# A change to a kernel

A Trainium2 kernel in raw Bass. Each change is traced through the code before it is run; then its result is given, and at the end why.

## The inputs

From the reference program:

~~~python
D_MODEL = 1024
BATCH = 1
SEQ = 256
DEPTH = 2
HEAD_DIM = 64
N_BRANCH = 4
BRANCH_WIDTH = D_MODEL // N_BRANCH
N_META = 16
BLOCK = 128
N_FRONT_PAD = BLOCK - N_META
SB_HEADS = BRANCH_WIDTH // HEAD_DIM
GLA_HEADS = BRANCH_WIDTH // HEAD_DIM
GLA_DK = HEAD_DIM // 2
GLA_DV = HEAD_DIM
GLA_LOW_RANK = 16
GLA_GATE_NORMALIZER = 16.0
ML_HEADS = BRANCH_WIDTH // HEAD_DIM
ML_DH = HEAD_DIM
CONV_WIDTH = 4
RET_HEADS = BRANCH_WIDTH // HEAD_DIM
RET_DH = HEAD_DIM
D_FF = -(-8 * D_MODEL // (3 * 256)) * 256
ROPE_BASE = 10000.0
NORM_EPS = 1e-6
IN_SPLIT_SIZES = (
    BRANCH_WIDTH, BRANCH_WIDTH, BRANCH_WIDTH,
    GLA_HEADS * GLA_DK, GLA_HEADS * GLA_DK, GLA_HEADS * GLA_DV,
    GLA_HEADS * GLA_DV, GLA_LOW_RANK,
    2 * BRANCH_WIDTH, BRANCH_WIDTH, ML_HEADS, ML_HEADS, BRANCH_WIDTH,
    BRANCH_WIDTH, BRANCH_WIDTH, BRANCH_WIDTH, BRANCH_WIDTH,
    N_BRANCH * D_MODEL,
)
IN_WIDTH = sum(IN_SPLIT_SIZES)
kernel_name = "hybrid_sb_gla_mlstm_retnet_block"
def setup_inputs(seed: int = 0) -> dict:
    key = jax.random.key(seed)
    ks = jax.random.split(key, 24)
    def nrm(k, shape, scale):
        return jax.random.normal(k, shape, F32) * scale
    def gain(k, shape):
        return 1.0 + 0.02 * jax.random.normal(k, shape, F32)
    return {
        'x': nrm(ks[0], (BATCH, SEQ, D_MODEL), 1.0),
        'meta_tokens': nrm(ks[1], (N_META, D_MODEL), 1.0),
        'norm_mix_pre': gain(ks[2], (DEPTH, D_MODEL)),
        'norm_mix_post': gain(ks[3], (DEPTH, D_MODEL)),
        'norm_ffn_pre': gain(ks[4], (DEPTH, D_MODEL)),
        'norm_ffn_post': gain(ks[5], (DEPTH, D_MODEL)),
        'w_in': nrm(ks[6], (DEPTH, D_MODEL, IN_WIDTH), D_MODEL ** -0.5),
        'gla_w_gate_up': nrm(ks[7], (DEPTH, GLA_LOW_RANK, GLA_HEADS * GLA_DK), GLA_LOW_RANK ** -0.5),
        'gla_b_gate': nrm(ks[8], (DEPTH, GLA_HEADS * GLA_DK), 0.1),
        'gla_norm': gain(ks[9], (DEPTH, GLA_HEADS * GLA_DV)),
        'ml_conv': nrm(ks[10], (DEPTH, CONV_WIDTH, 2 * BRANCH_WIDTH), CONV_WIDTH ** -0.5),
        'ml_b_i': nrm(ks[11], (DEPTH, ML_HEADS), 0.1),
        'ml_b_f': jnp.linspace(3.0, 6.0, ML_HEADS, dtype=F32)[None, :] + nrm(ks[12], (DEPTH, ML_HEADS), 0.1),
        'ml_norm': gain(ks[13], (DEPTH, BRANCH_WIDTH)),
        'ret_norm': gain(ks[14], (DEPTH, BRANCH_WIDTH)),
        'w_branch': nrm(ks[15], (DEPTH, N_BRANCH, BRANCH_WIDTH, D_MODEL), BRANCH_WIDTH ** -0.5),
        'b_merge': nrm(ks[16], (DEPTH, N_BRANCH, D_MODEL), 0.1),
        'w_out': nrm(ks[17], (DEPTH, D_MODEL, D_MODEL), D_MODEL ** -0.5),
        'ffn_w_gate': nrm(ks[18], (DEPTH, D_MODEL, D_FF), D_MODEL ** -0.5),
        'ffn_w_up': nrm(ks[19], (DEPTH, D_MODEL, D_FF), D_MODEL ** -0.5),
        'ffn_w_down': nrm(ks[20], (DEPTH, D_FF, D_MODEL), D_FF ** -0.5),
    }
def setup_inputs(seed=0):
    import zlib
    import numpy as np
    out = dict(_drawn_inputs(seed))
    spreads = {}
    factors = {'norm_ffn_post': 2.962,
     'gla_norm': 16.744,
     'ml_b_i': 64.0,
     'ml_norm': 18.404,
     'ret_norm': 18.164}
    for name, (base, spread) in spreads.items():
        noise = np.random.default_rng([zlib.crc32(name.encode()), seed]).standard_normal(out[name].shape)
        drawn = base * np.exp(spread * noise) if base else spread * noise
        out[name] = __import__('jax').numpy.asarray(drawn.astype(out[name].dtype))
    for name, factor in factors.items():
        out[name] = (out[name] * factor).astype(out[name].dtype)
    return out
~~~

## The kernel

This version passes the check below. Parts that the changes do not touch are left out, as marked.

~~~python
import itertools
from contextlib import ExitStack
import numpy as np
import concourse.bass as bass
from concourse import mybir
F32 = mybir.dt.float32
F32R = mybir.dt.float32r
ALU = mybir.AluOpType
ACT = mybir.ActivationFunctionType
ds = bass.ds
P = 128
D = 1024
KT = D // P
DEPTH = 2
META = 16
SEQ = 256
T = META + SEQ
HEADS = 4
HD = 64
DFF = 2816
FT = DFF // P
EPS = 1e-6
GLA_NORMALIZER = 16.0
NEG = -1e30
KB1, KB2 = META, META + P
SCW = 3 * P
# ... lines 27 to 30 left out
R_MIXPRE, R_MIXPOST, R_FFNPRE, R_FFNPOST, R_BGATE, R_GLAN, R_MLN, R_RETN, R_CONV, R_BMERGE = (
    0, 8, 16, 24, 32, 33, 35, 37, 39, 55)
NPAR = 87
# ... lines 34 to 38 left out
MIX_NO = {name: n for n, (name, _, _) in enumerate(MIX)}
TILES_OF = {"small": 1, "two": 2}
TURNS = ("mv", "gv", "rv", "sbv")
# ... lines 42 to 60 stand in the diff
    c["ident"][:] = np.eye(P)
    c["mean"][:] = 1.0 / D
    c["negtri"][:] = -(p[:, None] >= p[None, :]).astype(float)
    c["negones"][:] = -1
    c["eps"][:] = EPS
    r, head = p % 32, p // 32
# ... lines 67 to 70 left out
    q0 = np.arange(T)[None, :]
# ... lines 72 to 77 left out
    for h in range(HEADS):
        c["decay"][:, h * SCW:(h + 1) * SCW] = np.where(le, np.exp(log_gamma[h] * (q - p[:, None])), 0) / 8
    c["decay0"][:] = np.where(le0, np.exp(log_gamma[head][:, None] * (q0 - r[:, None])), 0) / 8
    half = HD // 2
    freq = (10000.0 ** (-np.arange(half, dtype=np.float32) / half)).astype(np.float32)
# ... lines 83 to 98 stand in the diff
           ("group", "gr"), ("load_tables", 1), ("conv", 0), ("group", "rg"), ("load_tables", 2), ("conv", 1), ("group", "gqk"),
           ("conv", 2), ("group", "rq"), ("conv", 3), ("group", "rk"), ("conv_silu",),
           ("group", "mv"), ("rot", 0), ("rot", 1),
# ... lines 102 to 135 left out
BEHIND = {
# ... lines 137 to 148 left out
    13: [("values", 2, 1), ("ret_scores0",), ("ret_scores", 0)],
    14: [("ret_scores", 1)],
# ... lines 151 to 162 stand in the diff
    29: [("branch", 3)],
    30: [("branch", 4)],
# ... lines 165 to 168 left out
def logit_place(j):
    pair, n = divmod(j // 2, 4)
# ... lines 171 to 175 left out
ROUND_AHEAD = 4
REST_AHEAD = 3
WARM_START, WARM_FIRST, WARM_NORM, WARM_PRE = 8, 4, 4, 3
RING, NORM_BANK = (0, 1, 2, 3), 5
# ... lines 180 to 184 left out
def plan_tiles():
    first, signal, place = [], [], []
# ... lines 187 to 205 left out
        turn = itertools.cycle(RING[:2])
# ... lines 207 to 238 left out
def build(nc, x, meta_tokens, norm_mix_pre, norm_mix_post, norm_ffn_pre, norm_ffn_post, w_in, gla_w_gate_up,
          gla_b_gate, gla_norm, ml_conv, ml_b_i, ml_b_f, ml_norm, ret_norm, w_branch, b_merge, w_out,
          ffn_w_gate, ffn_w_up, ffn_w_down, consts, out):
    TILE, SIGNAL, PLACE, TILE_OUT = plan_tiles()
    with ExitStack() as ctx:
        def sb(name, shape, dt=F32):
            return ctx.enter_context(nc.sbuf_tensor(name, shape, dt))
        def sem(name):
            return ctx.enter_context(nc.semaphore(name))
# ... lines 248 to 253 left out
        xh = sb("xh", [P, KT, T], F32R)
        xl = sb("xl", [P, KT, T], F32R)
        const = sb("const", [P, CONST_W])
        par = sb("par", [P, DEPTH, NPAR])
# ... lines 258 to 264 stand in the diff
        cut = {}
        at = 0
        for n, w in CONSTS:
            cut[n] = const[:, at:at + w]
            at += w
        def c3(name, n):
            return cut[name].rearrange("p (a b) -> p a b", a=n)
        def region(name, words):
            return ctx.enter_context(nc.sbuf_tensor(name, [P, words], F32))
# ... lines 274 to 299 left out
        M = dict(zip([n for n, _ in mix_spec], made))
        conv_at = b0 + sum(room(s) for _, s in mix_spec[:4])
        made, end = tenants(conv_at, [(n, s, F32) for n, s in gla_spec])
        M.update(zip([n for n, _ in gla_spec], made))
        assert end <= conv_at + 4 * 4 * (T + 3)
        (yh,), e1 = tenants(b0, [("yh", [P, 8, T], F32R)])
        (yl,), _ = tenants(e1, [("yl", [P, 8, T], F32R)])
# ... lines 307 to 314 left out
        (osq,), _ = tenants(b0, [("osq", [P, 6, T], F32)])
        (prows,), _ = tenants(b0, [("prows", [NPAR, DEPTH, P], F32)])
        (otok,), _ = tenants(b0, [("otok", [P, 2, D], F32)])
        banks = ctx.enter_context(nc.psum_tensor("banks", [P, 8, 512], F32))
        sc = [banks[:, 2 + i, :] for i in range(2)]
        ex, k0, e0, ops = (banks[:, 4 + i, :] for i in range(4))
        z_banks = [*sc, ex, e0]
        def meta_values(mix, pair):
# ... lines 323 to 332 stand in the diff
        branch_loaded = [sem(f"branch_loaded{i}") for i in range(2)]
        hi_ready, lo_ready = sem("hi_ready"), sem("lo_ready")
        half_used, tile_done = sem("half_used"), sem("tile_done")
        bank_free = [sem(f"bank_free{i}") for i in range(8)]
        first_loaded, const_loaded, par_loaded, par_late, meta_loaded, misc_set, bias_loaded = (
            sem(n) for n in ("first_loaded", "const_loaded", "par_loaded", "par_late", "meta_loaded", "misc_set", "bias_loaded"))
        x_loaded = [sem(f"x_loaded{i}") for i in range(2)]
        sq_ready = [[sem(f"sq_ready{n}_l{i}") for n in range(4)] for i in range(DEPTH)]
        out_rows, out_stored = sem("out_rows"), sem("out_stored")
        pair_done = sem("pair_done")
# ... lines 343 to 357 stand in the diff
         sb_keep, sb_p, ml_w, o_ready, o_free, den_dve, osq_ready,
         y_step, yh_ready, yl_ready, gates_ready, branch_free,
         half_ready, merge_step, mh_ready, ml_ready, ah_ready, al_ready, turn_ready, turn_free) = (per_layer(n) for n in names)
        G_MIX = [l * GROUPS for l in range(DEPTH)]
        G_LOGIT = [g + len(MIX) for g in G_MIX]
# ... lines 363 to 378 left out
        def bank_of(t):
            return banks[:, PLACE[t][0], :]
# ... lines 381 to 386 left out
        def wait_taken(eng, t, i=0, step=0):
            free, n, per = uses_of(t, step)
            eng.wait_ge(free, n + 1 + i * per)
        def group_tile(l, name):
            return TILE[l][("group", name)]
# ... lines 392 to 394 left out
                    parts[name](l, *which)
        def wait_h(eng, l, n, k):
# ... lines 397 to 402 stand in the diff
        PARAM_ROWS = [(r, src.rearrange("l (a p) -> a l p", p=P)) for r, src in (
            (R_MIXPRE, norm_mix_pre), (R_MIXPOST, norm_mix_post), (R_FFNPRE, norm_ffn_pre), (R_FFNPOST, norm_ffn_post),
# ... lines 405 to 412 left out
        def _(sp):
            def load(g, src, i=0, step=0, nk=KT):
                if g >= 2:
                    sp.wait_ge(hi_ready, 2 * (g - 1) + i * (2 * step))
                    sp.wait_ge(lo_ready, 2 * (g - 1) + i * (2 * step))
# ... lines 418 to 423 stand in the diff
                             x[0].rearrange("(b p) n -> p b n", p=P)[:, :, n * 512:n * 512 + 512]).then_inc(x_loaded[n], 16)
            load_rows(sp, PARAM_ROWS[4:7], par_loaded)
            for l in range(DEPTH):
                g = G_MIX[l]
                for name, c, kind in MIX:
                    if kind == "small":
                        load(g, cols(w_in[l], C_CODE, 32))
                        sp.dma_start(raw[g % 2][:, :, 32:64], cols(w_in[l], C_MI, 32)).then_inc(small_loaded, 16)
# ... lines 432 to 437 stand in the diff
                wo = w_out[l].rearrange("(k p) m -> p k m", p=P)
                wg = ffn_w_gate[l].rearrange("(k p) m -> p k m", p=P)
# ... lines 440 to 461 left out
            for n in range(4):
                half, b = n // 2, n % 2
# ... lines 464 to 468 left out
        def _(pe):
# ... lines 470 to 488 left out
            def features(t, g, c, mh, ml, q0, i=0, step=0):
                wh, wl = use_half(g, c, i, step)
                ps = open_tile(t, i, 2 * step)
                f = half_cols(g, c)
                for k in range(KT):
                    last = product(ps[:, 0:T - q0], wh[:, k, f], wl[:, k, f], mh[:, k, q0:], ml[:, k, q0:],
                                   k == 0, k == KT - 1)
                close_tile(last, t)
# ... lines 497 to 516 left out
            def mean_square(l, n, q0):
                t = TILE[l][f"norm{n}"]
                ps = open_tile(t)
                def tile(k):
                    pe.wait_ge(sq_ready[l][n], k + 1)
                    last = mm(ps[:, 0:T - q0], cut["mean"], sq[:, k, q0:], start=k == 0, stop=k == KT - 1)
# ... lines 523 to 533 left out
            def mean_square_first():
                t = TILE[0]["norm0"]
                ps = open_tile(t)
                pe.wait_ge(ss_ready, 10)
                mm(ps[:, 0:META], cut["mean"][0:META, :], sq[0:META, 0, 0:META], start=True, stop=True)
                for b, at in enumerate((KB1, KB2)):
                    for n in range(2):
                        last = mm(ps[:, at:at + P], cut["mean"], sq[:, 1 + 2 * b + n, 0:P], start=n == 0, stop=n == 1)
                close_tile(last, t)
            def first(l):
                g, t = G_MIX[l], group_tile(l, "small")
                assert MIX_NO["small"] == 0 and MIX_NO["mqk0"] == 1 and group_tile(l, "mqk0") == t + 1
                together([(t, g, 0), (t + 1, g + 1, 0), (t + 2, g + 1, 1)], in_step(FIRST_LAGS[l]), xh, xl, 0,
                         lambda k: pe.wait_ge(xh_ready[l], k + 1), lambda k: pe.wait_ge(xl_ready[l], k + 1))
# ... lines 548 to 554 stand in the diff
                    wait_taken(pe, group_tile(l, name) + j)
                if 0 < n < 3:
                    pe.wait_ge(turn_free[l], 2 * n)
                if n == 3:
                    pe.wait_ge(e0_free[l], 1)
                    wait_taken(pe, group_tile(l, "mqk0") + 1)
                ps, ps0 = turn_banks(name)
                for b, tok in enumerate((KB1, KB2)):
                    for j in range(2):
                        at = 256 * b + P * j
                        last = nc.tensor.transpose(ps[:, at:at + P], M["osb"][:, 2 * mix + j, tok:tok + P], cut["ident"])
                last.then_inc(turn_ready[l], 1)
                for j in range(2):
                    last = nc.tensor.transpose(ps0[0:META, P * j:P * j + P], M["osb"][:, 2 * mix + j, 0:META], cut["ident"])
                last.then_inc(turn_ready[l], 1)
            def gate(l):
                t = TILE[l][("gate",)]
# ... lines 572 to 586 stand in the diff
            def open_scores(l, mix, h):
                j = 4 * mix + h
# ... lines 589 to 595 left out
            def scores0(l, mix, qs, ks):
                d = open_scores0(l, mix)
                for h in range(HEADS):
                    i, rows = h // 2, head_rows[h]
                    last = mm(d[quad[h], 0:T], ks[rows, i, 0:32], qs[rows, i, :], start=True, stop=True)
                last.then_inc(k0_ready[l], 1)
            def scores(l, mix, i, qs, ks):
                dst = [open_scores(l, mix, 2 * i + h) for h in range(2)]
                for h in range(2):
                    mm(dst[h][:, 0:256], ks[head_rows[h], i, KB1:KB2], qs[head_rows[h], i, KB1:], start=True, stop=True)
                for h in range(2):
# ... lines 607 to 613 stand in the diff
                for h in (2 * i, 2 * i + 1):
# ... lines 615 to 620 stand in the diff
                    mm(k0[quad[h], 0:T], cut["negtri0"][quad[h], :], M["pt0"][quad[h], :], start=False, stop=False, skip_group_check=True)
                for h in heads:
                    mm(k0[quad[h], KB1:T], cut["negones"][:, 0:32], keep[:, h, 0:256], start=False, stop=False, skip_group_check=True)
# ... lines 624 to 631 left out
            def gla_scores0(l):
# ... lines 633 to 635 left out
                for h in range(HEADS):
                    mm(d[quad[h], 0:META], M["k00"][quad[h], :], M["q0"][quad[h], :], start=True, stop=True)
                    last = mm(d[quad[h], META:T], M["kr0"][quad[h], 0:32], M["qa"][quad[h], :], start=True, stop=True)
                last.then_inc(k0_ready[l], 1)
            def gla_scores(l, i):
                pe.wait_ge(ex_free[l], HEADS)
                dst = [open_scores(l, GLA, 2 * i + h) for h in range(2)]
                rows = [quad[2 * i + h] for h in range(2)]
# ... lines 644 to 649 left out
            def ml_exponent0(l):
                pe.wait_ge(ml_dve[l], 10)
                pe.wait_ge(e0_free[l], 1)
                for h in range(HEADS):
                    last = mm(e0[quad[h], 0:T], gl[:, 0:32], gr_rows[:, h, :], start=True, stop=True)
                last.then_inc(e0_ready[l], 1)
            def ml_exponent(l, h):
                pe.wait_ge(ex_free[l], HEADS + h)
                mm(ex[:, 0:256], gl[:, KB1:KB2], gr_rows[:, h, KB1:], start=True, stop=True)
                mm(ex[:, 256:SCW], gl[:, KB2:], gr_rows[:, h, KB2:], start=True, stop=True).then_inc(ex_ready[l], 1)
            def wait_p(l, mix, h):
                if mix == SB:
                    pe.wait_ge(sb_p0, l + 1)
                    pe.wait_ge(sb_p[l], h + 1)
                else:
                    pe.wait_ge(k0_free[l], mix + 1)
# ... lines 666 to 678 stand in the diff
                if n:
                    pe.wait_ge(o_free[l], n)
# ... lines 681 to 688 left out
                for h in heads:
                    last = mm(ops[head_rows[h], KB2:T], M["v"][:, 1, mix, h * HD:h * HD + HD], M["pt"][:, h, 256:SCW], start=False, stop=True)
# ... lines 691 to 701 left out
            def ret_scores0(l):
                pe.wait_ge(rot_done[l], 4)
                scores0(l, RET, M["rq"], M["rk"])
# ... lines 705 to 720 stand in the diff
                    pe.wait_ge(spread_free[l], 6)
                    pe.wait_ge(yh_ready[l], 8)
                    pe.wait_ge(yl_ready[l], 8)
                wh, wl = use_half(G_LOGIT[l] + at // 2, at % 2)
                c = at % 2 * P
                for pair in range(2):
# ... lines 727 to 729 left out
                    for n in (2 * pair, 2 * pair + 1):
                        for k in range(2):
                            last = product(branch_banks[j % 3][:, n % 2, 0:T - q0], wh[:, 2 * n + k, c:c + P], wl[:, 2 * n + k, c:c + P],
# ... lines 733 to 739 stand in the diff
                "ml_scores": lambda l, i: scores(l, ML, i, mq, mk), "ml_den": ml_den,
                "ret_scores0": ret_scores0, "ret_scores": lambda l, i: scores(l, RET, i, M["rq"], M["rk"]),
# ... lines 742 to 760 left out
            def down(l):
                q0, g, t = q_start(l), G_DOWN[l], TILE[l]["down"]
                with pe.Fori(0, 2) as i:
                    for j in range(6):
                        n = DOWN_K[j % 3]
                        for c in range(2):
                            wh, wl = use_half(g + j, c, i, 6)
                            tt = t + 2 * (j // 3) + c
# ... lines 769 to 788 left out
                nc.tensor.transpose(ps[:, 0:META], xt[0:META, 0, f], cut["ident"][0:META, 0:META])
                nc.tensor.transpose(ps[:, KB1:KB2], xt[:, 1, f], cut["ident"])
                close_tile(nc.tensor.transpose(ps[:, KB2:T], xt[:, 2, f], cut["ident"]), k)
# ... lines 792 to 795 left out
                close_tile(nc.tensor.transpose(open_tile(t)[:, 0:NPAR], prows[:, l, :], cut["ident"][0:NPAR, 0:NPAR]), t)
# ... lines 797 to 817 left out
                    last = nc.tensor.transpose(ps[:, c * P:c * P + P], hT[:, 4 * half + c, META + b * P:META + b * P + P], cut["ident"])
                close_tile(last, TILE_OUT + n)
        @block.scalar
        def _(act):
# ... lines 822 to 843 left out
            def taken(ins, t):
                ins.then_inc(bank_free[PLACE[t][0]], 1)
# ... lines 846 to 879 left out
            def first(l):
                t, half = group_tile(l, "small"), 2 * G_MIX[l] + ROUND_AHEAD
                wait_tile(act, t)
                taken(fn(M["small"][:], bank_of(t)[:, 0:T], ACT.Identity, bias=ifbias[:, l:l + 1]), t)
                round_half(half + 1)
                for j in range(2):
                    wait_tile(act, t + 1 + j)
# ... lines 887 to 909 stand in the diff
                    elif j:
                        round_half(half)
                        round_half(half + 1)
            def logit(l, j):
# ... lines 914 to 916 left out
                at = n * KT + m
                taken(fn(gates[:, at, q0:], bank_of(t)[:, 0:T - q0], ACT.Sigmoid if j >= SIGMOID_FROM else ACT.Identity,
                         bias=par[:, l, R_BMERGE + at:R_BMERGE + at + 1]), t)
                round_half(2 * G_LOGIT[l] + logit_half(j) + ROUND_AHEAD)
            def mo_sigmoid(l):
                for j in range(2):
                    wait_taken(act, group_tile(l, "mo") + j)
                fn(M["mo"][:], M["mo"][:], ACT.Sigmoid).then_inc(mo_ready, 1)
            def gate_sigmoid(l, n):
                q0, v = q_start(l), gates[:].rearrange("p (n m) t -> p n m t", n=4)
                for j in (8 + 2 * n, 8 + 2 * n + 1) if n < 4 else (18, 19):
                    wait_taken(act, TILE[l][("logit", j)])
                v = v[:, n, 0:4, q0:] if n < 4 else v[:, 0:2, 4:6, q0:]
                fn(v, v, ACT.Sigmoid).then_inc(gates_ready[l], 1)
            def gate(l):
# ... lines 932 to 951 left out
            def gla_exp_(l):
# ... lines 953 to 955 left out
                for dst, src, scale, bias in ((M["qa"], cum[:, KB1:], s, ref[:, 0:1]), (M["qb"], cum[:, KB2:], s, ref[:, 1:2]),
                                              (M["q0"], cum[:, 0:META], s, 0.0), (M["kr0"], cum[:, 0:KB2], -s, ref[:, 2:3]),
# ... lines 958 to 965 stand in the diff
            def sb_soft0(l):
                act.wait_ge(k0_ready[l], 1)
# ... lines 968 to 979 left out
            def ml_w0(l):
                act.wait_ge(e0_free[l], 2)
                fn(M["gwork2"][:], M["gwork"][:], ACT.Exp).then_inc(ml_w[l], 1)
            def ml_w_(l, h):
                act.wait_ge(ex_free[l], HEADS + h + 1)
                if h >= 2:
                    act.wait_ge(sc_free[l], 4 * ML + h - 1)
# ... lines 987 to 1000 stand in the diff
                fn(r, r, ACT.Exp, scale=-0.5).then_inc(hrstd_ready, 1)
            def round_y(l, n):
                fn(yh[:, n, :], M["osb"][:, n, :], ACT.Copy).then_inc(yh_ready[l], 1)
            def y_plain(l):
                for n in range(2):
                    act.wait_ge(o_free[l], n + 1)
                    round_y(l, n)
            def y_rest(l, p):
                act.wait_ge(y_step[l], p + 1)
# ... lines 1010 to 1113 left out
        def _(dve):
# ... lines 1115 to 1125 left out
            def taken(ins, t):
                ins.then_inc(bank_free[PLACE[t][0]], 1)
# ... lines 1128 to 1177 left out
            def first(l):
# ... lines 1179 to 1183 left out
            def group(l, name):
# ... lines 1185 to 1187 left out
            def turn(l, name):
                mix, n = V_OF[name], TURNS.index(name)
                ps, ps0 = turn_banks(name)
                dve.wait_ge(pad_set[l], 5)
                dve.wait_ge(turn_ready[l], 2 * n + 1)
                nc.vector.tensor_copy(M["v"][:, :, mix, :], ps.rearrange("p (b c) -> p b c", b=2)).then_inc(turn_free[l], 1)
                dve.wait_ge(turn_ready[l], 2 * n + 2)
                for h in range(HEADS):
                    ins = nc.vector.tensor_copy(meta_values(mix, h // 2)[quad_real[h], h % 2 * HD:h % 2 * HD + HD], ps0[0:META, h * HD:h * HD + HD])
                ins.then_inc(turn_free[l], 1)
            def logit(l, j):
                rest_of_half(2 * G_LOGIT[l] + logit_half(j) + REST_AHEAD)
# ... lines 1200 to 1211 stand in the diff
                if j == 0:
                    for name in ("mqk0", "mqk1"):
                        for c in range(2):
                            wait_taken(dve, group_tile(l, name) + c)
                    dve.wait_ge(pad_set[l], 3)
                for t in range(4):
                    tap = par[:, l, R_CONV + 4 * j + t:R_CONV + 4 * j + t + 1]
                    src = M["conv_in"][:, t, j:j + T]
# ... lines 1220 to 1236 left out
            def ml_rows(l):
                rows, small = M["rows"], M["small"]
# ... lines 1239 to 1243 left out
                nc.vector.tensor_copy(rows[32:36, 0, :], rows[64:68, 2, :]).then_inc(ml_dve[l], 1)
                dve.wait_ge(ml_dve[l], 3)
                tt(rows[32:36, 1, :], small[32:36, :], rows[32:36, 0, :], ALU.subtract).then_inc(ml_dve[l], 1)
                dve.wait_ge(ml_dve[l], 4)
                scan(rows[32:36, 2, :], rows[32:36, 1, :], rows[32:36, 1, :], 0.0, ALU.max, ALU.max).then_inc(ml_dve[l], 1)
                dve.wait_ge(ml_dve[l], 5)
                nc.vector.tensor_copy(gl[0:4, :], rows[32:36, 1, :]).then_inc(ml_dve[l], 1)
# ... lines 1251 to 1256 stand in the diff
                    dve.wait_ge(gla_exp[l], n + 1)
                    tt(dst[:], dst[:], src[:, c:c + dst.shape[1]], ALU.mult).then_inc(gla_ops[l], 1)
            def wait_spent(l, mix, pair):
                dve.wait_ge(o_ready[l], 2 * (mix - 1) + pair + 1)
            def sb_keep_head(l, h):
                dve.wait_ge(sb_soft[l], 3 * (h + 2))
                stt(M["pt"][:, h, :], z_banks[h][:, 0:SCW], 0.0, M["sb2"][:, h % 2, :], ALU.max, ALU.add).then_inc(sc_free[l], 1)
                dve.wait_ge(sc_free[l], h + 1)
                tt(M["pt"][:, h, :], M["pt"][:, h, :], cut["mask_lt"], ALU.mult).then_inc(sb_keep[l], 1)
            pt, pt0, sa = M["pt"], M["pt0"], M["sa"]
# ... lines 1267 to 1297 left out
            def ml_p0(l):
                dve.wait_ge(k0_ready[l], ML + 1)
                dve.wait_ge(ml_w[l], 1)
                wait_spent(l, ML, 1)
                stt(pt0[:], k0[:, 0:T], ML_SCALE, M["gwork2"][:], ALU.mult, ALU.mult).then_inc(k0_free[l], 1)
            def ml_p(l, h):
                j = 4 * ML + h
                dve.wait_ge(sc_ready[l], j + 1)
                dve.wait_ge(ml_w[l], h + 2)
                wait_spent(l, ML, h // 2)
# ... lines 1308 to 1316 stand in the diff
                tt(pt0[:], k0[:, 0:T], cut["decay0"], ALU.mult).then_inc(k0_free[l], 1)
            def ret_p(l, h):
# ... lines 1319 to 1321 left out
                tt(pt[:, h, :], sc[j % 2][:, 0:SCW], c3("decay", 4)[:, h, :], ALU.mult).then_inc(sc_free[l], 1)
            def head_var(l):
# ... lines 1324 to 1330 stand in the diff
            def y_plain(l):
                rest_of_y(l, 0, 0)
                rest_of_y(l, 1, 1)
            def y_rest(l, p):
# ... lines 1335 to 1341 stand in the diff
                    dve.wait_ge(mo_ready, l + 1)
                tt(osb[:, n, :], osb[:, n, :], M[gate][:, n % 2, :], ALU.mult).then_inc(y_step[l], 1)
                rest_of_y(l, p + 2, n)
            by_branch = gates[:].rearrange("p (n m) t -> p n m t", n=4)
            def rest_of_merged(l, m):
                q0 = q_start(l)
                dve.wait_ge(mh_ready[l], m + 1)
                tt(gathered_l[:, m, q0:], acc[:, m % 2, q0:], gathered_h[:, m, q0:].bitcast(F32), ALU.subtract).then_inc(ml_ready[l], 1)
            def branch(l, m):
                q0 = q_start(l)
                at = 2 * G_LOGIT[l] + branch_half(m)
# ... lines 1353 to 1418 left out
                for j in range(2 * NDOWN):
                    rest_of_half(2 * G_DOWN[l] + j + REST_AHEAD)
# ... lines 1421 to 1430 stand in the diff
                ts(gr_rows[0:4, h, :], ones[0:4, :], cut["ident"][0:4, h:h + 1], None, ALU.mult).then_inc(misc_set, 1)
            pads(0)
# ... lines 1433 to 1455 left out
        def _(pool):
            tt = nc.gpsimd.tensor_tensor
# ... lines 1458 to 1495 left out
~~~

## The check

Each version is built for the chip and then run in the instruction-level simulator with its race detector on. The run must end, and the outputs must be finite and agree with the reference within bounds. A version can fail by a data race, a semaphore race, a deadlock, NaN or inf, wrong values, a read of memory that it has not written, or a refusal by the build. The simulator fills memory that was never written with NaN and refuses most reads of bytes that still belong to an earlier tile. The race detector takes semaphore waits and drains, with what follows from them, as order. Queue order serves between TensorE's matmuls and transposes, except in the row-tile case below; on another engine it does not order a compute instruction's write after an earlier compute instruction's read, whatever the distance. It also counts as data races, when nothing orders them, two engines on one PSUM bank and 32-partition quadrant, reads included; two matmuls from different row tiles of one tiling mode into one bank and quadrant; and two Pool instructions in which different Q7 cores both read or both write the same 16 partitions, the cores being counted from each operand's start partition. A wait on an engine's compute instruction covers its earlier compute instructions. Most reads of SBUF or PSUM bytes last written under another tensor's name are refused, padding included.

## Change 1, to the kernel above

~~~diff
--- before.py
+++ after.py
@@ -42,19 +42,23 @@
 SB, GLA, ML, RET = range(4)
 NORM_ORDER = (4, 5, 2, 3, 6, 7)
 ML_SCALE = HD ** -0.5
+QUERY_ONLY = ("gr", "rg", "rq", "mo", "sbq")
+SWAP_BEHIND = {"rv": "rq", "sbq": "rk"}
 V_OF = {"sbv": SB, "gv": GLA, "mv": ML, "rv": RET}
 NLOGIT, NBRANCH, NOUT, NGU, NDOWN = 16, 4, 4, FT, 12
 ALONE = 26
 MERGING = NLOGIT + NBRANCH
 GROUPS = len(MIX) + NLOGIT + NBRANCH + NOUT + NGU + NDOWN
 DOWN_K = (8, 8, 6)
-CONSTS = [("ident", 128), ("mean", 128), ("eps", 1), ("negtri", 128), ("negones", 128), ("perm", 128), ("negtri0", 32),
+CONSTS = [("ident", 128), ("mean", 128), ("eps", 1), ("negtri", 128), ("negones", 128), ("negtri0", 32),
           ("mask_lt", SCW), ("neg_lt", SCW), ("neg_le", SCW), ("mask_le", SCW),
           ("mask_lt0", T), ("neg_lt0", T), ("neg_le0", T), ("mask_le0", T),
           ("decay", 4 * SCW), ("decay0", T), ("cos", T), ("sin", T),
-          ("headsum", 6 * 12), ("headbc", 6 * P), ("denind", 16), ("denind0", 4), ("negind", 4)]
+          ("headsum", 3 * 32), ("headbc", 6 * P), ("denind", 32), ("negind", 4)]
 CONST_FIRST = 257
 CONST_W = sum(w for _, w in CONSTS)
+def head_row(pair, i):
+    return 32 * (2 * pair + i) if pair < 2 else 32 * (pair - 2) + 1 + i
 def constants():
     c = {n: np.zeros((P, w), np.float64) for n, w in CONSTS}
     p = np.arange(P)
@@ -83,16 +87,13 @@
     ang = (np.arange(T, dtype=np.float32)[None, :] * freq[:, None]).astype(np.float32).astype(np.float64)
     c["cos"][:] = np.tile(np.cos(ang), (4, 1))
     c["sin"][:] = np.tile(np.concatenate([-np.sin(ang), np.sin(ang)]), (2, 1))
-    other = np.where(p % HD < half, p + half, p - half)
-    c["perm"][other, p] = 1
+    c["headsum"][:HD, 0] = c["headsum"][HD:, 32] = 1.0 / HD
+    c["headsum"][:HD, 64 + 1] = c["headsum"][HD:, 64 + 2] = 1.0 / HD
     for pair in range(6):
         for i in range(P):
-            j = 2 * pair + i // HD
-            c["headsum"][i, pair * 12 + j] = 1.0 / HD
-            c["headbc"][j, pair * P + i] = 1
+            c["headbc"][head_row(pair, i // HD), pair * P + i] = 1
+    c["denind"][:, 0] = 1
     for h in range(HEADS):
-        c["denind"][:, h * 4 + h] = 1
-        c["denind0"][:, h] = head == h
         c["negind"][32 + h, h] = -1
     return np.concatenate([c[n] for n, _ in CONSTS], axis=1).astype(np.float32)
 PROJECT = [("first",), ("group", "mqk1"), ("gate",), ("load_tables", 0), ("silu_tables",),
@@ -151,12 +152,7 @@
     15: [("values", 3, 0)],
     16: [("values", 3, 1)],
     17: [("headsum",)],
-    19: [("headbc", 0)],
-    20: [("headbc", 1)],
-    21: [("headbc", 2)],
-    22: [("headbc", 3)],
-    23: [("headbc", 4)],
-    24: [("headbc", 5)],
+    19: [("headbc",)],
     26: [("branch", 0)],
     27: [("branch", 1)],
     28: [("branch", 2)],
@@ -258,7 +254,7 @@
         ifbias = sb("ifbias", [P, DEPTH])
         wgate = sb("wgate", [P, DEPTH, P])
         glaref = sb("glaref", [P, 4])
-        dm2 = sb("dm2", [12, T])
+        dm2 = sb("dm2", [P, T])
         ones = sb("ones", [P, T])
         gl = sb("gl", [P, T])
         gr_rows = sb("gr_rows", [P, HEADS, T])
@@ -323,10 +319,11 @@
             if pair == 0:
                 return M["v0"][:, mix, :]
             return M["v0b" if mix in (SB, RET) else "v0c"][:, mix // 3 if mix in (SB, RET) else mix - GLA, :]
+        def turned_of(name):
+            return M["sa"] if name == "rq" else M["sb2"]
         def turn_banks(name):
             return (ops, k0) if name == "sbv" else (sc[0], sc[1])
-        rot_banks = [ex, e0]
-        spread_banks = sc
+        spread_banks = [banks[:, 2 + p, :] for p in range(6)]
         branch_banks = [banks[:, 2 + 2 * i:4 + 2 * i, :] for i in range(3)]
         raw_loaded = [sem(f"raw_loaded{i}") for i in range(2)]
         small_loaded = sem("small_loaded")
@@ -343,15 +340,16 @@
         ss_ready = sem("ss_ready")
         mo_ready, den_abs, hrstd_ready, hlog_ready, sb_p0, sb_keep0, den_ready, ml_em = (
             sem(n) for n in ("mo_ready", "den_abs", "hrstd_ready", "hlog_ready", "sb_p0", "sb_keep0", "den_ready", "ml_em"))
+        em_spread, swapped = sem("em_spread"), {name: sem(f"swapped_{name}") for name in ("rq", "rk")}
         names = """
-            rot_ready rot_free spread_ready spread_free sq_summed
+            rot_sin spread_ready spread_free sq_summed
             silu_ready silu_scaled rstd_ready xn_ready xh_ready xl_ready post_scaled h_ready pad_set
             rot_cos rot_done conv_step conv_done gla_soft gla_dve gla_exp gla_ops ml_soft ml_dve
             sc_ready sc_free ex_ready ex_free k0_ready k0_free e0_ready e0_free sb_soft sb_keep
             sb_p ml_w o_ready o_free den_dve osq_ready
             y_step yh_ready yl_ready gates_ready branch_free half_ready merge_step mh_ready
             ml_ready ah_ready al_ready turn_ready turn_free""".split()
-        (rot_ready, rot_free, spread_ready, spread_free,
+        (rot_sin, spread_ready, spread_free,
          sq_summed, silu_ready, silu_scaled, rstd_ready, xn_ready, xh_ready, xl_ready, post_scaled, h_ready,
          pad_set, rot_cos, rot_done, conv_step, conv_done, gla_soft, gla_dve, gla_exp, gla_ops, ml_soft,
          ml_dve, sc_ready, sc_free, ex_ready, ex_free, k0_ready, k0_free, e0_ready, e0_free, sb_soft,
@@ -397,6 +395,8 @@
             eng.wait_ge(h_ready[l], n // 2 * KT + k + 1)
         def q_start(l):
             return META if l == DEPTH - 1 else 0
+        def group_start(l, name):
+            return q_start(l) if name in QUERY_ONLY else 0
         head_rows = [slice(HD * (h % 2), HD * (h % 2) + HD) for h in range(HEADS)]
         quad = [slice(32 * h, 32 * h + 32) for h in range(HEADS)]
         quad_real = [slice(32 * h, 32 * h + META) for h in range(HEADS)]
@@ -418,6 +418,12 @@
                 sp.dma_start(raw[g % 2][:, 0:nk, 0:src.shape[2]], src).then_inc(raw_loaded[g % 2], 16)
             def cols(w, c, n=256):
                 return w.rearrange("(k p) n -> p k n", p=P)[:, :, c:c + n]
+            def swap(l, name):
+                for j in range(2):
+                    wait_taken(sp, group_tile(l, name) + j)
+                for at in range(0, P, HD):
+                    for to, src in ((at, at + 32), (at + 32, at)):
+                        sp.dma_start(turned_of(name)[to:to + 32, :, 0:T], M[name][src:src + 32, :, :]).then_inc(swapped[name], 16)
             sp.dma_start(xt[0:META, 0, :], meta_tokens).then_inc(meta_loaded, 16)
             for n in range(2):
                 sp.dma_start(xt[:, 1:3, n * 512:n * 512 + 512],
@@ -432,6 +438,8 @@
                         sp.dma_start(raw[g % 2][:, :, 64:128], cols(w_in[l], C_MF, 64)).then_inc(small_loaded, 16)
                     else:
                         load(g, cols(w_in[l], c))
+                    if name in SWAP_BEHIND:
+                        swap(l, SWAP_BEHIND[name])
                     g += 1
                 wm = w_in[l].rearrange("(k p) n -> p k n", p=P)
                 wb = w_branch[l].rearrange("n (k p) m -> p (n k) m", p=P)
@@ -548,7 +556,7 @@
             def group(l, name):
                 g, t = G_MIX[l] + MIX_NO[name], group_tile(l, name)
                 for j in range(2):
-                    features(t + j, g, j, xh, xl, 0)
+                    features(t + j, g, j, xh, xl, group_start(l, name))
             def turn(l, name):
                 mix, n = V_OF[name], TURNS.index(name)
                 for j in range(2):
@@ -572,15 +580,6 @@
                 wait_taken(pe, group_tile(l, "small"))
                 pe.wait_ge(bias_loaded, 48)
                 close_tile(mm(open_tile(t)[:, 0:T], wgate[:, l, :], M["small"][:], start=True, stop=True), t)
-            def rot(l, i):
-                name = ("rq", "rk")[i // 2]
-                pe.wait_ge(const_loaded, 48)
-                wait_taken(pe, group_tile(l, name) + i % 2)
-                if i == 0:
-                    wait_taken(pe, group_tile(l, "mqk1"))
-                if i >= 2:
-                    pe.wait_ge(rot_free[l], i - 1)
-                mm(rot_banks[i % 2][:, 0:T], cut["perm"], M[name][:, i % 2, :], start=True, stop=True).then_inc(rot_ready[l], 1)
             def logit(l, j):
                 n = logit_half(j)
                 features(TILE[l][("logit", j)], G_LOGIT[l] + n // 2, n % 2, xh, xl, q_start(l))
@@ -607,7 +606,7 @@
                     mm(dst[h][:, 256:SCW], ks[head_rows[h], i, KB2:], qs[head_rows[h], i, KB2:], start=True, stop=True).then_inc(sc_ready[l], 1)
             def sb_scores(l, i):
                 qs, ks = M["sbq"], M["sbk"]
-                pe.wait_ge(rot_free[l], 4)
+                pe.wait_ge(rot_done[l], 4)
                 pe.wait_ge(turn_free[l], 6)
                 for h in (2 * i, 2 * i + 1):
                     mm(z_banks[h][:, 0:256], ks[head_rows[h], i, KB1:KB2], qs[head_rows[h], i, KB1:], start=True, stop=False)
@@ -615,6 +614,7 @@
                     mm(z_banks[h][:, 256:SCW], ks[head_rows[h], i, KB2:], qs[head_rows[h], i, KB2:], start=False, stop=True).then_inc(sc_ready[l], 1)
             def sb_exponent(l, i):
                 keep, heads = M["pt"], (2 * i, 2 * i + 1)
+                pe.wait_ge(const_loaded, 48)
                 pe.wait_ge(sb_keep0, l + 1)
                 pe.wait_ge(sb_keep[l], 2 * i + 2)
                 for h in heads:
@@ -666,13 +666,14 @@
                     pe.wait_ge(sc_free[l], 4 * mix + h + 1)
             def ml_den(l):
                 pe.wait_ge(e0_free[l], 2)
-                den = c3("denind", 4)
-                wait_p(l, ML, 0)
-                mm(e0[0:4, 0:T], cut["denind0"], M["pt0"][:], start=True, stop=False)
                 for h in range(HEADS):
                     wait_p(l, ML, h)
-                    mm(e0[0:4, KB1:T], den[:, h, :], M["pt"][:, h, 0:256], start=False, stop=False)
-                    last = mm(e0[0:4, KB2:T], den[:, h, :], M["pt"][:, h, 256:SCW], start=False, stop=h == 3)
+                for h in range(HEADS):
+                    mm(e0[quad[h], 0:T], cut["denind"][quad[h], :], M["pt0"][quad[h], :], start=True, stop=False)
+                for h in range(HEADS):
+                    mm(e0[quad[h], KB1:T], cut["denind"], M["pt"][:, h, 0:256], start=False, stop=False)
+                for h in range(HEADS):
+                    last = mm(e0[quad[h], KB2:T], cut["denind"], M["pt"][:, h, 256:SCW], start=False, stop=True)
                 last.then_inc(den_ready, 1)
             def values(l, mix, pair):
                 n = 2 * mix + pair
@@ -705,16 +706,23 @@
             def headsum(l):
                 t = TILE[l][("headsum",)]
                 ps = open_tile(t)
-                for p in range(6):
-                    pe.wait_ge(osq_ready[l], 6)
-                    last = mm(ps[0:12, 0:T], c3("headsum", 6)[:, p, :], osq[:, p, :], start=p == 0, stop=p == 5)
+                total = c3("headsum", 3)
+                pe.wait_ge(osq_ready[l], 6)
+                for g in range(HEADS):
+                    mm(ps[quad[g], 0:T], total[:, g % 2, :], osq[:, g // 2, :], start=True, stop=False)
+                for g in range(HEADS):
+                    last = mm(ps[quad[g], 0:T], total[:, 2, :], osq[:, 2 + g, :], start=False, stop=True)
                 close_tile(last, t)
-            def headbc(l, p):
+            def headbc(l):
                 pe.wait_ge(hrstd_ready, l + 1)
                 pe.wait_ge(sc_free[l], 4 * HEADS)
-                if p >= 2:
-                    pe.wait_ge(spread_free[l], p - 1)
-                mm(spread_banks[p % 2][:, 0:T], c3("headbc", 6)[:, p, :], M["rows"][:, 0, :], start=True, stop=True).then_inc(spread_ready[l], 1)
+                pe.wait_ge(ex_free[l], 2 * HEADS)
+                pe.wait_ge(k0_free[l], 4)
+                pe.wait_ge(den_abs, l + 1)
+                pe.wait_ge(o_free[l], 8)
+                for p in range(6):
+                    rows = slice(HD * p, HD * p + HD) if p < 2 else quad[p - 2]
+                    mm(spread_banks[p][:, 0:T], c3("headbc", 6)[rows, p, :], M["rows"][rows, 0, :], start=True, stop=True).then_inc(spread_ready[l], 1)
             def branch(l, m):
                 q0, at = q_start(l), branch_half(m)
                 if m == 0:
@@ -733,7 +741,7 @@
                                            yh[:, 2 * n + k, q0:], yl[:, 2 * n + k, q0:], k == 0, k == 1)
                     last.then_inc(half_used if pair else pair_done, 1)
             parts = {
-                "first": first, "group": group, "turn": turn, "gate": gate, "rot": rot, "logit": logit, "headsum": headsum, "headbc": headbc,
+                "first": first, "group": group, "turn": turn, "gate": gate, "logit": logit, "headsum": headsum, "headbc": headbc,
                 "sb_scores0": sb_scores0, "sb_scores": sb_scores,
                 "sb_exponent": sb_exponent, "gla_scores0": gla_scores0, "gla_scores": gla_scores,
                 "ml_exponent0": ml_exponent0, "ml_exponent": ml_exponent, "ml_scores0": ml_scores0,
@@ -887,23 +895,23 @@
                     taken(fn(M["conv_in"][:, j, 3:], bank_of(t + 1 + j)[:, 0:T], ACT.Copy), t + 1 + j)
                     round_half(half + 2 + j)
             def group(l, name):
-                t = group_tile(l, name)
+                t, q0 = group_tile(l, name), group_start(l, name)
                 half = 2 * (G_MIX[l] + MIX_NO[name]) + ROUND_AHEAD
                 for j in range(2):
                     wait_tile(act, t + j)
-                    ps = bank_of(t + j)[:, 0:T]
+                    ps = bank_of(t + j)[:, 0:T - q0]
                     if name == "mqk1":
                         ins = fn(M["conv_in"][:, 3 - j, 3:], ps, ACT.Copy)
                     elif name == "gqk":
                         ins = fn((M["gq"], M["gk"])[j][:], ps, ACT.Copy, scale=(HD // 2) ** -0.5 if j == 0 else 1.0)
                     elif name in ("gr", "rg"):
-                        ins = fn(M[name][:, j, :], ps, ACT.Silu)
+                        ins = fn(M[name][:, j, q0:], ps, ACT.Silu)
                     elif name == "sbq":
-                        ins = fn(M["sbq"][:, j, :], ps, ACT.Copy, scale=HD ** -0.5)
+                        ins = fn(M["sbq"][:, j, q0:], ps, ACT.Copy, scale=HD ** -0.5)
                     elif name in V_OF:
                         ins = fn(M["osb"][:, 2 * V_OF[name] + j, :], ps, ACT.Copy)
                     else:
-                        ins = fn(M[name][:, j, :], ps, ACT.Copy)
+                        ins = fn(M[name][:, j, q0:], ps, ACT.Copy)
                     taken(ins, t + j)
                     if name != "mqk1":
                         round_half(half + j)
@@ -958,8 +966,12 @@
                                               (M["kr1"], cum[:, KB1:], -s, ref[:, 3:4]), (M["k00"], cum[:, 0:32], -s, 0.0)):
                     fn(dst[:], src, ACT.Exp, scale=scale, bias=bias).then_inc(gla_exp[l], 1)
             def ml_em_(l):
-                act.wait_ge(ml_dve[l], 11)
-                fn(M["rows"][0:4, 1, :], M["rows"][32:36, 0, :], ACT.Exp, scale=-1.0).then_inc(ml_em, 1)
+                rows = M["rows"]
+                act.wait_ge(ml_dve[l], 12)
+                fn(rows[32:36, 0, :], rows[32:36, 0, :], ACT.Exp, scale=-1.0).then_inc(ml_em, 1)
+                act.wait_ge(ml_em, l + 1)
+                for h in range(HEADS):
+                    act.dma_start(rows[32 * h:32 * h + 1, 1, :], rows[32 + h:33 + h, 0, :]).then_inc(em_spread, 16)
             def take_out(l, n):
                 act.wait_ge(o_ready[l], n + 1)
                 fn(M["osb"][:, n, :], ops[:, 0:T], ACT.Copy).then_inc(o_free[l], 1)
@@ -987,14 +999,14 @@
                 fn(M["sb2"][:, h % 2, :], M["sa"][:, h % 2, :], ACT.Exp).then_inc(ml_w[l], 1)
             def den_abs_(l):
                 act.wait_ge(den_ready, l + 1)
-                act.wait_ge(ml_em, l + 1)
-                fn(M["rows"][0:4, 0, :], e0[0:4, 0:T], ACT.Abs).then_inc(den_abs, 1)
+                act.wait_ge(em_spread, 64 * (l + 1))
+                fn(M["rows"][:, 0, :], e0[:, 0:T], ACT.Abs).then_inc(den_abs, 1)
             def head_square(l, p):
                 n = NORM_ORDER[p]
                 act.wait_ge(o_free[l], n + 1)
                 fn(osq[:, p, :], M["osb"][:, n, :], ACT.Square).then_inc(osq_ready[l], 1)
             def head_rstd(l):
-                r = M["rows"][0:12, 0, :]
+                r = M["rows"][:, 0, :]
                 wait_taken(act, TILE[l][("headsum",)])
                 fn(r, r, ACT.Ln).then_inc(hlog_ready, 1)
                 act.wait_ge(hlog_ready, l + 1)
@@ -1200,12 +1212,12 @@
             def rot(l, i):
                 name = ("rq", "rk")[i // 2]
                 v = M[name][:, i % 2, :]
-                turned = M["sa"][:, i % 2, 0:T]
+                turned = turned_of(name)[:, i % 2, 0:T]
                 dve.wait_ge(const_loaded, 48)
-                dve.wait_ge(rot_ready[l], i + 1)
-                tt(turned, rot_banks[i % 2][:, 0:T], cut["sin"], ALU.mult).then_inc(rot_free[l], 1)
+                dve.wait_ge(swapped[name], 64 * (l + 1))
+                tt(turned, turned, cut["sin"], ALU.mult).then_inc(rot_sin[l], 1)
                 tt(v, v, cut["cos"], ALU.mult).then_inc(rot_cos[l], 1)
-                dve.wait_ge(rot_free[l], i + 1)
+                dve.wait_ge(rot_sin[l], i + 1)
                 dve.wait_ge(rot_cos[l], i + 1)
                 tt(v, v, turned, ALU.add).then_inc(rot_done[l], 1)
             def conv(l, j):
@@ -1251,6 +1263,8 @@
                 for h in range(HEADS):
                     ts(gr_rows[32:36, h, :], rows[32:36, 2, :], cut["negind"][32:36, h:h + 1], None, ALU.mult).then_inc(ml_dve[l], 1)
                 tt(rows[32:36, 0, :], rows[32:36, 0, :], rows[32:36, 2, :], ALU.add).then_inc(ml_dve[l], 1)
+                dve.wait_ge(ml_dve[l], 10)
+                nc.vector.memset(rows[:, 1, :], 1.0).then_inc(ml_dve[l], 1)
             def gla_decay(l):
                 for n, (dst, src, c) in enumerate(((M["qa"], M["gq"], KB1), (M["qb"], M["gq"], KB2), (M["q0"], M["gq"], 0),
                                                    (M["kr0"], M["gk"], 0), (M["kr1"], M["gk"], KB1), (M["k00"], M["gk"], 0))):
@@ -1308,9 +1322,9 @@
                 stt(pt[:, h, :], sc[j % 2][:, 0:SCW], ML_SCALE, M["sb2"][:, h % 2, :], ALU.mult, ALU.mult).then_inc(sc_free[l], 1)
             def den_square(l):
                 dve.wait_ge(den_abs, l + 1)
-                tt(M["rows"][0:4, 2, :], M["rows"][0:4, 0, :], M["rows"][0:4, 1, :], ALU.max).then_inc(den_dve[l], 1)
+                tt(M["rows"][:, 2, :], M["rows"][:, 0, :], M["rows"][:, 1, :], ALU.max).then_inc(den_dve[l], 1)
                 dve.wait_ge(den_dve[l], 1)
-                tt(dm2[0:4, :], M["rows"][0:4, 2, :], M["rows"][0:4, 2, :], ALU.mult).then_inc(den_dve[l], 1)
+                tt(dm2[:], M["rows"][:, 2, :], M["rows"][:, 2, :], ALU.mult).then_inc(den_dve[l], 1)
             def ret_p0(l):
                 wait_spent(l, RET, 1)
                 dve.wait_ge(k0_ready[l], RET + 1)
@@ -1324,7 +1338,7 @@
                 t = TILE[l][("headsum",)]
                 wait_tile(dve, t)
                 dve.wait_ge(den_dve[l], 2)
-                taken(stt(M["rows"][0:12, 0, :], dm2[:], EPS, bank_of(t)[0:12, 0:T], ALU.mult, ALU.add), t)
+                taken(stt(M["rows"][:, 0, :], dm2[:], EPS, bank_of(t)[:, 0:T], ALU.mult, ALU.add), t)
             def rest_of_y(l, i, n):
                 dve.wait_ge(yh_ready[l], i + 1)
                 tt(yl[:, n, :], M["osb"][:, n, :], yh[:, n, :].bitcast(F32), ALU.subtract).then_inc(yl_ready[l], 1)
@@ -1335,7 +1349,7 @@
                 osb, n = M["osb"], NORM_ORDER[p]
                 row, gate = {GLA: (R_GLAN, "gr"), ML: (R_MLN, "mo"), RET: (R_RETN, "rg")}[n // 2]
                 dve.wait_ge(spread_ready[l], p + 1)
-                stt(osb[:, n, :], osb[:, n, :], par[:, l, row + n % 2:row + n % 2 + 1], spread_banks[p % 2][:, 0:T],
+                stt(osb[:, n, :], osb[:, n, :], par[:, l, row + n % 2:row + n % 2 + 1], spread_banks[p][:, 0:T],
                     ALU.mult, ALU.mult).then_inc(spread_free[l], 1)
                 dve.wait_ge(spread_free[l], p + 1)
                 if gate == "mo":
@@ -1421,10 +1435,9 @@
             nc.vector.memset(ifbias[:], 0.0).then_inc(misc_set, 1)
             nc.vector.memset(ones[:], 1.0).then_inc(misc_set, 1)
             nc.vector.memset(wgate[:], 0.0).then_inc(misc_set, 1)
-            nc.vector.memset(dm2[:], 1.0).then_inc(misc_set, 1)
             nc.vector.memset(gl[:], 0.0).then_inc(misc_set, 1)
             nc.vector.memset(gr_rows[:], 0.0).then_inc(misc_set, 1)
-            dve.wait_ge(misc_set, 6)
+            dve.wait_ge(misc_set, 5)
             nc.vector.memset(gl[32:36, :], 1.0).then_inc(misc_set, 1)
             dve.wait_ge(first_loaded, 16)
             for h in range(HEADS):
~~~

### Trace

1. The diff, hunk by hunk.
 - Constants: `perm` and `denind0` leave. `headsum` becomes 3*32 wide and `denind` 32; `head_row`, `QUERY_ONLY` and `SWAP_BEHIND` arrive.
 - `BEHIND`: six `headbc` entries become one. `dm2` becomes [P, T].
 - `spread_banks` become banks 2 to 7. New semaphores: `em_spread`, `swapped`, `rot_sin`. `rot_ready` and `rot_free` leave.
 - `group_start`: five groups start at column 16 in layer 1.
 - SP gains `swap`, four DMAs into `sa` or `sb2`. PE loses `rot`.
 - PE `sb_scores`, `sb_exponent`, `ml_den`, `headsum` and `headbc` are rewritten.
 - ACT `group` writes `[:, j, q0:]`. `ml_em_` gains four DMAs. `den_abs_` and `head_rstd` span 128 partitions.
 - DVE: `rot` reads the swapped copy, a `memset` of `rows[:, 1, :]` is added, and denominator work spans 128 partitions. The `dm2` memset goes, so the `misc_set` wait falls from 6 to 5.

2. Head placement. `head_row(0,0)=0`, `(0,1)=32`, `(1,0)=64`, `(1,1)=96`; pair 2 gives 1 and 2, pair 5 gives 97 and 98. In `headsum`, quadrant g=0 takes `total[:, 0, :]` of `osq` 0 into row 0, then `total[:, 2, :]` of `osq` 2 into rows 1 and 2. g=3 takes `total[:, 1, :]` of `osq` 1 into row 96, and `osq` 5 into 97 and 98. These agree. `start=True` clears one bank by one quadrant, so the second loop accumulates as the Trainium skill's PSUM page states. Placement closes.

3. `ml_den`. Each quadrant of `e0` opens with a K=32 product from `M["pt0"][quad[h], :]`, then takes two K=128 products. All 32 rows of each quadrant are written; only row 32h is nonzero. The mix of a K=32 product and a K=128 product in one quadrant involves different tiling modes, not two row tiles of one mode. All `wait_p` calls stand before the first matmul. `den_abs_` then reads only written PSUM.

4. Rows chain. `ml_dve`: the copy is 3, subtract 4, scan 5, `gl` copy 6, four `gr_rows` 7 to 10, add 11, memset 12. The memset waits for 10, past the scan (5) and the copy (6) that read `rows[32:36, 1, :]`. ACT waits for 12, takes the exponential in place, waits `ml_em` l+1, then issues 4 DMAs adding 64. `den_abs_` waits 64*(l+1) before it overwrites `rows[:, 0, :]`. The maximum with 1.0 keeps spare rows at 1, so `dm2` is 1 there and Ln sees EPS. The write of `rows[:, 2, :]` follows update 11 through `ml_em` and `den_abs`. Closed, no NaN there.

5. `headbc`. Bank p+2 for p=0..5 covers sc0, sc1, ex, k0, e0, ops. The waits are `sc_free` 16, `ex_free` 8, `k0_free` 4, `den_abs` l+1, `o_free` 8: one per bank user. Each product has its own bank, so its differing row tiles do not meet. `branch` still waits for `spread_free` 6.

6. `misc_set`. The kept waits are on `ifbias`, `ones`, `wgate`, `gl`, `gr_rows`: five. Other waiters are in lines left out; the removed memset was the fourth, so a wait of 3 for the bias tiles would be unaffected. Nothing printed fails.

7. SP `swap`. Four DMAs of [32, 2, 272] raise `swapped` by 64 per layer, and `rot` waits `64 * (l + 1)`. Rows 0..31 receive 32..63 and the reverse, per 64 block, matching the removed permutation. Could SP block the loads that release `rq`? The swap sits after the `rv` load and waits on `rq`, an earlier group; no printed cycle appears. MIX order is left out. SB's use of `sa` and `sb2` follows scores, and those wait `rot_done` 4.

8. Column start. For l=1, `group_start` returns 16 for `gr`, `rg`, `rq`, `mo`, `sbq`. PE writes `ps[:, 0:256]` and ACT writes `M["rq"][:, j, 16:]`. Who writes columns 0 to 15 in layer 1? No line in the diff: `pad_set` keeps its counts 3 and 5, and the pads are untouched.

9. Who reads those columns in layer 1? `swap` reads `M[name][src:src + 32, :, :]`, all 272. `rot` takes `v = M[name][:, i % 2, :]` in place. `scores0` reads `qs[rows, i, :]`, all 272, for RET; SB's form is left out. `mo_sigmoid` runs over `M["mo"][:]`. `y_rest` multiplies by `M[gate][:, n % 2, :]`. None was narrowed, while elsewhere layer-1 reads carry `q0:` (`yh[:, 2 * n + k, q0:]`).

10. Do the columns still hold layer 0 data under their own name? The mix tensors are laid from `b0` (`conv_at = b0 + sum(room(s) for _, s in mix_spec[:4])`). `tenants(b0, [("yh", [P, 8, T], F32R)])` places 8704 bytes at the same `b0`, `yl` another 8704 behind, and `osq` and `otok` start there too. One [P, 2, 272] tensor takes 2176 bytes, so `yh` alone equals four such tensors and `yh` with `yl` spans 17408 bytes of the block. Lines 307 to 314 hold more tenants, unseen. `pad_set[l]` being per layer shows that conv and value pads must be reset after layer 0.

11. Which mix tensor lies at which byte is not printed. `gr`, `mo` and `rg` must live while `yh` is written, so `yh` cannot lie on those; `rq` and `sbq` are finished by then and are natural occupants of its bytes. If either lies there, layer 0's `yh` or a later tenant was the last writer of columns 0 to 15, and layer 1's `swap` reads them under `rq`. That read is refused. Were all five outside shared bytes, stale finite layer 0 values would only reach columns 0 to 15, which layer 1 discards.

12. Forecast. Counts, banks and the new DMA chains close. The open item is the full-width read of query tensors whose first 16 columns layer 1 no longer writes, in a block shared with `yh`, `yl` and other tenants. The exact placement is unprinted, which leaves a pass possible. The likelier first failure is the refused read by `swap` of `rq`, or another unnarrowed read in layer 1.

Verdict before the run: it reads memory that it has not written, or goes out of bounds (chance of passing: 35 in 100).

### Result

The version read memory that it had not written, or went out of bounds.

~~~text
RuntimeError: Attempt to read data for sbuf tensor rq_56 (id: 33) accessed memory that's potentially conflicting with
  - ah_87 (line 275, 
~~~

## Trying a fix

Step 11 found this fault. The refused read is of `rq_56` (id 33); the later tenant there is `ah_87`, opened at line 275, where the message is cut. A repair must give columns 0 to 15 of all five `QUERY_ONLY` tensors layer 1 values of their own.

~~~diff
--- before.py
+++ after.py
@@ -901,4 +901,6 @@
                     wait_tile(act, t + j)
                     ps = bank_of(t + j)[:, 0:T - q0]
+                    if q0:
+                        fn(M[name][:, j, 0:q0], ones[:, 0:q0], ACT.Copy, scale=0.0)
                     if name == "mqk1":
                         ins = fn(M["conv_in"][:, 3 - j, 3:], ps, ACT.Copy)
~~~

In layer 1, ScalarE writes zeros to the 16 columns of each half after the same `wait_tile` as the projection copy, and the following `taken` covers both writes. `swap`, `rot`, the scores and the gates then read finite columns that are discarded later. `ones` is set long before, and layer 0 waits order it. No count or space changes. The remaining risk is a second fault later in layer 1, or a left-out definition of `fn`. Chance of passing: 83 in 100.

The patched version passed the check.

The pass confirms that zeros written in columns 0 to 15 end the refused reads; the patched version was not run on a chip. It cures the fault and keeps the narrowed projection products, but gives up part of the narrower ScalarE work: two extra writes in each of five groups. Narrowing the readers `swap`, `rot`, `scores0`, `mo_sigmoid` and `y_rest`, with any in left-out lines, was another place to mend, so the "must" of the try was too strong. Layer 0's waits order the memset of `ones` before these ScalarE reads: `ml_em_` waits for `ml_dve[l]` 12, which a VectorE memset issued later raises. No run tested each tensor's zeros alone.

## Why change 1 failed

The check decides the case: most reads of bytes last written under another tensor's name are refused, even when the result is discarded, and this one was. Before the change, ScalarE's `fn(M[name][:, j, :], ps, ACT.Copy)` rewrote all 272 columns in each layer, so full-width readers met current bytes whatever tenant had stood there between.

On a chip the stale bytes would be read too. The printed code discards the first 16 query columns in layer 1 for the output (`branch` reads `yh[..., q0:]`), yet `ml`/`ret` intermediates in left-out lines may use them, so harm is unclear.

The trace in hindsight. Steps 8 to 11 decided it. Step 11 left two tenants open, "layer 0's `yh` or a later tenant", and its second branch held. Placement rested on left-out lines, as steps 10 and 11 said.

Step 7's question whether SP could block its own loads is answered by the run: the patched version keeps `SWAP_BEHIND` and `swap` as they were and ends, so no deadlock arose there.

Step 9's readers of `rq`, `mo` and the gates are full width as quoted, and the patched version leaves them so. Step 9 quoted no reader of `sbq`; the printed `sb_scores` starts its query reads at `KB1`, while `sb_scores0` is left out.

To carry over. When a write is narrowed to skip columns in a later layer, check every reader of that tensor for full-width access, including DMAs and in-place operations, and whether the tensor shares bytes with a tenant written between the layers.
